# A change to a kernel

A Trainium2 kernel in raw Bass for eight cores. Each change is traced through the code before it is run; then its result is given, and at the end why.

## The inputs

From the reference program:

~~~python
D_MODEL = 1024
BATCH = 8
SEQ = 4096
DEPTH = 1
CHUNK = 64
D_MIX = D_MODEL
HEAD_DIM = 64
SGU_HEADS = 8
SGU_WIDTH = SGU_HEADS * HEAD_DIM
SGU_BLOCK = 128
FOX_HEADS = 8
FOX_WIDTH = FOX_HEADS * HEAD_DIM
Q_BLOCK = 128
D_FF = 2816
EPS = 1e-6
N_OUT_GROUPS = SGU_HEADS + FOX_HEADS
SPLITS = (SGU_WIDTH, 2 * SGU_WIDTH, 2 * SGU_WIDTH + FOX_WIDTH,
          2 * SGU_WIDTH + 2 * FOX_WIDTH, 2 * SGU_WIDTH + 3 * FOX_WIDTH)
IN_COLS = 2 * SGU_WIDTH + 3 * FOX_WIDTH + FOX_HEADS
def setup_inputs(seed: int = 0) -> dict:
    key = jax.random.key(seed)
    ks = jax.random.split(key, 24)
    n = lambda k, shape, s: jax.random.normal(k, shape, jnp.float32) * s
    L = DEPTH
    return {
        "x": jax.random.normal(ks[0], (BATCH, SEQ, D_MODEL), jnp.float32),
        "ffn1_norm_g": 1.0 + n(ks[1], (L, D_MODEL), 0.02),
        "ffn1_w1": n(ks[2], (L, D_MODEL, D_FF), D_MODEL ** -0.5),
        "ffn1_w3": n(ks[3], (L, D_MODEL, D_FF), D_MODEL ** -0.5),
        "ffn1_w2": n(ks[4], (L, D_FF, D_MODEL), D_FF ** -0.5),
        "mix_norm_g": 1.0 + n(ks[5], (L, D_MODEL), 0.02),
        "w_in": n(ks[6], (L, D_MODEL, IN_COLS), D_MODEL ** -0.5),
        "fox_f_bias": 2.0 + n(ks[7], (L, FOX_HEADS), 0.1),
        "sgu_ln_g": 1.0 + n(ks[8], (L, SGU_WIDTH), 0.02),
        "sgu_ln_b": n(ks[9], (L, SGU_WIDTH), 0.02),
        "sgu_w_s": n(ks[10], (L, SGU_HEADS, SGU_BLOCK, SGU_BLOCK), SGU_BLOCK ** -0.5),
        "sgu_b_s": 1.0 + n(ks[11], (L, SGU_HEADS, SGU_BLOCK), 0.1),
        "mix_out_g": 1.0 + n(ks[12], (L, D_MIX), 0.02),
        "w_out": n(ks[13], (L, D_MIX, D_MODEL), D_MIX ** -0.5),
        "ffn2_norm_g": 1.0 + n(ks[14], (L, D_MODEL), 0.02),
        "ffn2_w1": n(ks[15], (L, D_MODEL, D_FF), D_MODEL ** -0.5),
        "ffn2_w3": n(ks[16], (L, D_MODEL, D_FF), D_MODEL ** -0.5),
        "ffn2_w2": n(ks[17], (L, D_FF, D_MODEL), D_FF ** -0.5),
        "final_norm_g": 1.0 + n(ks[18], (D_MODEL,), 0.02),
    }
~~~

## The kernel

This version passes the check below. Parts that the changes do not touch are left out, as marked.

~~~python
import numpy as np
from contextlib import ExitStack
import concourse.bass as bass
import concourse.mybir as mybir
from concourse.bass_utils import run_bass_kernel_spmd
F32 = mybir.dt.float32
BF16 = mybir.dt.bfloat16
AF = mybir.ActivationFunctionType
ALU = mybir.AluOpType
AX = mybir.AxisListType
D = 1024
DFF = 2816
NFF = 22
# ... lines 14 to 21 stand in the diff
    def __init__(self, nc):
        def sem(name):
            return nc.alloc_semaphore("F_s_" + name)
        self.cst, self.ident = sem("cst"), sem("ident")
        self.wg, self.w2 = [sem("wg0"), sem("wg1")], sem("w2")
        self.xin = [sem("xin0"), sem("xin1")]
        self.xr = [sem("xr%d" % i) for i in range(NX)]
        self.st = [sem("st%d" % i) for i in range(NX)]
        self.sq, self.std, self.rstd, self.hbf = sem("sq"), sem("std"), sem("rstd"), sem("hbf")
        self.tp, self.hT = sem("tp"), sem("hT")
        self.pa, self.pb, self.sil, self.aT = sem("pa"), sem("pb"), sem("sil"), sem("aT")
        self.py, self.xadd = sem("py"), sem("xadd")
        self.sq2, self.std2, self.rstd2, self.fin = sem("sq2"), sem("std2"), sem("rstd2"), sem("fin")
def ffn_phase(nc, F, S, src, dst, gd, w1d, w3d, w2d, identd, epsd, fgd, ph):
    NT = S // 512
    NSUB = S // 128
# ... lines 38 to 41 left out
    with ExitStack() as es:
        def sb(name, shape, dt):
            return es.enter_context(nc.sbuf_tensor("%s_%s" % (ph, name), shape, dt))
        def ps(name, shape, dt):
            return es.enter_context(nc.psum_tensor("%s_%s" % (ph, name), shape, dt))
# ... lines 47 to 49 left out
        xin = [sb("xin%d" % i, [128, D], F32) for i in range(2)]
        hbf = [sb("hbf%d" % i, [128, D], BF16) for i in range(2)]
        ssq = sb("ssq", [128, NSUB], F32)
        std = sb("std", [128, NSUB], F32)
        rstd = sb("rstd", [128, NSUB], F32)
        hT = sb("hT", [128, 8, 512], BF16)
        ident = sb("ident", [128, 128], BF16)
        gfm = sb("gfm", [128, 8], F32)
        eps = sb("eps", [128, 1], F32)
# ... lines 59 to 67 left out
        tp = [ps("tp%d" % i, [128, 8, 128], BF16) for i in range(2)]
        pa = [ps("pa%d" % i, [128, 512], F32) for i in range(2)]
        pb = [ps("pb%d" % i, [128, 512], F32) for i in range(2)]
        py = [ps("py%d" % i, [128, 512], F32) for i in range(2)]
        s_cst, s_ident, s_wg, s_w2 = F.cst, F.ident, F.wg, F.w2
        s_xin, s_xr, s_st = F.xin, F.xr, F.st
        s_sq, s_std, s_rstd, s_hbf, s_tp, s_hT = F.sq, F.std, F.rstd, F.hbf, F.tp, F.hT
# ... lines 75 to 77 left out
        def sp_prog(e):
# ... lines 79 to 82 left out
            def load_x(g):
                if g >= 2:
                    e.wait_ge(s_hbf, g - 1)
                e.dma_start(out=xin[g % 2][:, :], in_=src[(g - g0) * 128:(g - g0 + 1) * 128, :]).then_inc(s_xin[g % 2], 16)
# ... lines 87 to 119 left out
        def pe_prog(e):
            def transposes(g):
                e.wait_ge(s_hbf, g + 1)
                if g >= 2:
                    e.wait_ge(s_hT, g - 1)
                for k in range(8):
                    ins = e.transpose(out=tp[g % 2][:, k, :], in_=hbf[g % 2][:, k * 128:(k + 1) * 128], identity=ident[:, :])
                ins.then_inc(s_tp, 1)
# ... lines 128 to 167 left out
            def norm(g):
                e.wait_ge(s_xin[g % 2], 16 * (g // 2 + 1))
                if g >= 2:
                    e.wait_ge(s_tp, g - 1)
                e.activation(out=hbf[g % 2][:, :], in_=xin[g % 2][:, :], func=AF.Square,
                             accum_out=ssq[:, g - g0:g - g0 + 1]).then_inc(s_sq, 1)
                e.wait_ge(s_sq, g + 1)
                e.activation(out=std[:, g - g0:g - g0 + 1], in_=ssq[:, g - g0:g - g0 + 1], func=AF.Sqrt, scale=1.0 / D,
                             bias=eps[:, 0:1]).then_inc(s_std, 1)
# ... lines 177 to 203 left out
        def dve_prog(e):
            def norm(g):
                e.wait_ge(s_std, g + 1)
                e.reciprocal(out=rstd[:, g - g0:g - g0 + 1], in_=std[:, g - g0:g - g0 + 1]).then_inc(s_rstd, 1)
                e.wait_ge(s_rstd, g + 1)
                e.tensor_scalar(out=hbf[g % 2][:, :], in0=xin[g % 2][:, :], scalar1=rstd[:, g - g0:g - g0 + 1], scalar2=None,
                                op0=ALU.mult).then_inc(s_hbf, 1)
            def evac(g):
                s = g % 4
                e.wait_ge(s_tp, g + 1)
                e.tensor_tensor(out=hT[:, :, s * 128:(s + 1) * 128], in0=tp[g % 2][:, :, :],
                                in1=gfm[:, :].unsqueeze(2).to_broadcast([128, 8, 128]), op=ALU.mult).then_inc(s_hT, 1)
# ... lines 216 to 257 left out
def b0_phase(nc, dr, Wo, wsT, B2c):
    with ExitStack() as es:
        def sb(name, shape, dt):
            return es.enter_context(nc.sbuf_tensor("B0_" + name, shape, dt))
        def sem(name):
            return nc.alloc_semaphore("B0_s_" + name)
# ... lines 264 to 267 left out
        lnb = sb("lnb", [128, 8, 64], F32)
# ... lines 269 to 271 left out
        prs = es.enter_context(nc.psum_tensor("B0_prs", [128, 8], F32))
        s_ld, s_wo, s_ws, s_prs, s_rs, s_b2 = sem("ld"), sem("wo"), sem("ws"), sem("prs"), sem("rs"), sem("b2")
        def sp_prog(e):
# ... lines 275 to 278 left out
            e.dma_start(out=lnb[:, :, :], in_=dr["lnb"].rearrange("p (h c) -> p h c", c=64)).then_inc(s_ld, 16)
            e.dma_start(out=bsT[:, :], in_=dr["bsT"]).then_inc(s_ld, 16)
            e.wait_ge(s_ld, 96)
        def dve_prog(e):
            e.wait_ge(s_ld, 96)
            for kc in range(8):
                e.tensor_scalar(out=Wo[:, kc, :], in0=wost[:, kc, :], scalar1=ogfm[:, kc:kc + 1], scalar2=None,
                                op0=ALU.mult).then_inc(s_wo, 1)
            e.memset(onesb[:, :], 1.0).then_inc(s_ws, 1)
            e.tensor_tensor(out=wsT[:, :, :], in0=wsf[:, :, :], in1=smk[:, :].unsqueeze(1).to_broadcast([128, 8, 128]),
                            op=ALU.mult).then_inc(s_ws, 1)
# ... lines 290 to 292 left out
            e.tensor_tensor(out=B2c[:, :, :], in0=lnb[:, :, :], in1=rs[:, :].unsqueeze(2).to_broadcast([128, 8, 64]),
                            op=ALU.mult).then_inc(s_b2, 1)
            e.wait_ge(s_b2, 1)
            e.tensor_tensor(out=B2c[:, :, :], in0=B2c[:, :, :], in1=bsT[:, :].unsqueeze(2).to_broadcast([128, 8, 64]),
                            op=ALU.add).then_inc(s_b2, 1)
            e.wait_ge(s_b2, 2)
            e.wait_ge(s_wo, 8)
        def pe_prog(e):
            e.wait_ge(s_ws, 2)
            for h in range(8):
                ins = mm(e, prs[:, h:h + 1], wsT[:, h, :], onesb[:, 0:1], True, True)
            ins.then_inc(s_prs, 1)
        with nc.Block() as block:
# ... lines 306 to 314 stand in the diff
        def ps(name, shape, dt):
            return es.enter_context(nc.psum_tensor("B1_" + name, shape, dt))
# ... lines 317 to 331 stand in the diff
        one8 = sb("one8", [8, 1], F32)
        qst = sb("qst", [128, 4, 512], BF16)
        kst = sb("kst", [128, 4, 512], BF16)
        vst = sb("vst", [128, 4, 4, 192], BF16)
        yst = sb("yst", [128, 4, 512], BF16)
        augq = sb("augq", [8, 6, 512], BF16)
        augk = sb("augk", [8, 6, 512], BF16)
# ... lines 339 to 408 stand in the diff
            e.wait_ge(s_kd, 128 * NCH)
            for q in (s_qa, s_ka, s_vd, s_yd):
# ... lines 411 to 420 stand in the diff
                if g >= 2:
                    e.wait_ge(s_hT, g - 1)
# ... lines 423 to 569 stand in the diff
                    ys = slice((y % 4) * 128, (y % 4 + 1) * 128)
# ... lines 571 to 611 stand in the diff
                        e.wait_ge(s_ka, 16 * c)
# ... lines 613 to 688 stand in the diff
            block.vector(dve_prog)
            block.gpsimd(pool_prog)
            block.sync(sp_prog)
def wpart_slots(NCH):
    at, tail = {}, {}
    for c in range(NCH):
        left = 32 if c > 0 else 0
        nxt = 0
        for h in range(8):
# ... lines 698 to 707 left out
def b2_phase(nc, S, x1, x2, qTd, kTd, vd, ysTd, dr, Wo):
    NCH = S // 512
    NSUB = S // 128
    NV = NSUB // 8
    NU = 8 * NCH
    with ExitStack() as es:
        def sb(name, shape, dt):
            return es.enter_context(nc.sbuf_tensor("B2_" + name, shape, dt))
        def ps(name, shape, dt):
            return es.enter_context(nc.psum_tensor("B2_" + name, shape, dt))
        def sem(name):
            return nc.alloc_semaphore("B2_s_" + name)
# ... lines 720 to 726 left out
        X = [sb("X%d" % i, [128, 512], BF16) for i in range(2)]
# ... lines 728 to 737 left out
        s_cst, s_zq, s_zk = sem("cst"), sem("zq"), sem("zk")
# ... lines 739 to 743 left out
        s_S, s_P, s_PV, s_O = sem("S"), sem("P"), sem("PV"), sem("O")
# ... lines 745 to 893 left out
        def dve_prog(e):
# ... lines 895 to 917 left out
            for u in range(NU):
# ... lines 919 to 932 left out
                e.tensor_tensor(out=X[u % 2][:, :], in0=Ocp[u % 2][:, :], in1=Ocp[u % 2][:, :], op=ALU.mult).then_inc(s_X, 1)
# ... lines 934 to 942 left out
def build_nc(S=4096):
    nc = bass.Bass("TRN2", target_bir_lowering=False)
    NSUB = S // 128
# ... lines 946 to 951 left out
    f1w1 = din("f1w1", [128, 8, DFF])
    f1w3 = din("f1w3", [128, 8, DFF])
    f1w2 = din("f1w2", [128, NFF, D])
    f2g = din("f2g", [128, 8])
    f2w1 = din("f2w1", [128, 8, DFF])
    f2w3 = din("f2w3", [128, 8, DFF])
    f2w2 = din("f2w2", [128, NFF, D])
    fg = din("fg", [128, D])
# ... lines 960 to 966 stand in the diff
    out = nc.dram_tensor("out", [S, D], F32, kind="ExternalOutput").ap()
    x1 = dint("x1s", [S, D], F32)
    x2 = dint("x2s", [S, D], F32)
    qTd = dint("qTd", [8, 70, S], BF16)
    kTd = dint("kTd", [8, 70, S], BF16)
    vd = dint("vd", [NSUB, 128, 768], BF16)
    ysTd = dint("ysTd", [512, S], BF16)
    F = FfnSems(nc)
    ffn_phase(nc, F, S, x, x1, f1g, f1w1, f1w3, f1w2, ident, epsd, None, "A")
    with ExitStack() as es:
        Wo = es.enter_context(nc.sbuf_tensor("Wo", [128, 8, D], BF16))
        wsT = es.enter_context(nc.sbuf_tensor("wsT", [128, 8, 128], BF16))
        B2c = es.enter_context(nc.sbuf_tensor("B2c", [128, 8, 64], F32))
# ... lines 980 to 984 left out
def fm(v, n):
    return np.ascontiguousarray(np.asarray(v, np.float32).reshape(n, 128).T)
def wl(w, n):
    w = np.asarray(w, np.float32)
    return np.ascontiguousarray(w.reshape(n, 128, w.shape[1]).transpose(1, 0, 2))
def make_inmaps(inp, S, ncores):
# ... lines 991 to 995 left out
    b2b = np.zeros((128, 128), np.float32)
    b2b[64:, 64:] = 1.0 / 64
    b2b[:64, 64:] = EPS / 64
    shared = {
        "f1g": fm(g("ffn1_norm_g")[0], 8), "f1w1": wl(g("ffn1_w1")[0], 8), "f1w3": wl(g("ffn1_w3")[0], 8),
        "f1w2": wl(g("ffn1_w2")[0], NFF),
        "f2g": fm(g("ffn2_norm_g")[0], 8), "f2w1": wl(g("ffn2_w1")[0], 8), "f2w3": wl(g("ffn2_w3")[0], 8),
        "f2w2": wl(g("ffn2_w2")[0], NFF),
# ... lines 1004 to 1010 stand in the diff
        "ws": np.ascontiguousarray(g("sgu_w_s")[0].transpose(2, 0, 1)),
        "bsT": np.ascontiguousarray(g("sgu_b_s")[0].T),
        "og": fm(g("mix_out_g")[0], 8), "wo": wl(g("w_out")[0], 8),
        "nmask": -30000.0 * (pi[:, None] > pi[None, :]).astype(np.float32),
        "smask": ((pi[None, :] // 64) >= (pi[:, None] // 64)).astype(np.float32),
        "b2a": b2a, "b2b": b2b,
    }
    xs = g("x")
# ... lines 1019 to 1025 left out
def kernel(**inputs):
    S = 4096
# ... lines 1028 to 1035 left out
~~~

## The check

Each version is built for the chip and then run in the instruction-level simulator with its race detector on. The run must end, and the outputs must be finite and agree with the reference within bounds. A version can fail by a data race, a semaphore race, a deadlock, NaN or inf, wrong values, a read of memory that it has not written, or a refusal by the build. The simulator fills memory that was never written with NaN and refuses most reads of bytes that still belong to an earlier tile.

## Change 1, to the kernel above

~~~diff
--- before.py
+++ after.py
@@ -14,8 +14,6 @@
 NX = 3
 EPS = 1e-6
 INC = 2568
-GC1 = 0.044715
-GC2 = 1.5957691216057308
 def mm(e, out, lhsT, rhs, first, last):
     return e.matmul(out, lhsT=lhsT, rhs=rhs, start=first, stop=last)
 class FfnSems:
@@ -306,9 +304,14 @@
             block.tensor(pe_prog)
             block.vector(dve_prog)
             block.sync(sp_prog)
+NSLOT = 21
+def sub_at(T, off, NCH):
+    c, r = divmod(T - off, NSLOT)
+    return 4 * c + r // 2 if 0 <= c < NCH and r in (0, 2, 4, 6) else None
 def b1_phase(nc, S, src, qTd, kTd, vd, ysTd, dr, wsT, B2c):
     NCH = S // 512
     NSUB = S // 128
+    TEND = NSLOT * NCH + 12
     with ExitStack() as es:
         def sb(name, shape, dt):
             return es.enter_context(nc.sbuf_tensor("B1_" + name, shape, dt))
@@ -317,15 +320,16 @@
         def sem(name):
             return nc.alloc_semaphore("B1_s_" + name)
         Win = sb("Win", [128, 8, INC], BF16)
-        xin = [sb("xin%d" % i, [128, D], F32) for i in range(2)]
+        xin = [sb("xin%d" % i, [128, D], F32) for i in range(4)]
         hbf = [sb("hbf%d" % i, [128, D], BF16) for i in range(2)]
+        sqj = sb("sqj", [128, D], BF16)
         ssq = sb("ssq", [128, NSUB], F32)
-        std = sb("std", [128, NSUB], F32)
+        ms = sb("ms", [128, NSUB], F32)
         rstd = sb("rstd", [128, NSUB], F32)
+        mhalf = sb("mhalf", [128, 8], F32)
         hT2 = [sb("hT%d" % i, [128, 8, 512], BF16) for i in range(2)]
         ident = sb("ident", [128, 128], BF16)
-        gfm = sb("gfm", [128, 8], F32)
-        eps = sb("eps", [128, 1], F32)
+        gbc = sb("gbc", [128, D], F32)
         lng = sb("lng", [128, 512], F32)
         fb = sb("fb", [8, 1], F32)
         nfb = sb("nfb", [8, 1], F32)
@@ -339,70 +343,77 @@
         ef = sb("ef", [8, 512], F32)
         lf = sb("lf", [8, 512], F32)
         Fc = [sb("Fc%d" % i, [8, 512], F32) for i in range(2)]
-        tmpU = [sb("tmpU%d" % i, [128, 512], F32) for i in range(3)]
-        tmpV = [sb("tmpV%d" % i, [128, 512], F32) for i in range(3)]
-        gu = [sb("gu%d" % i, [128, 512], F32) for i in range(3)]
-        gv = [sb("gv%d" % i, [128, 512], F32) for i in range(3)]
-        nbf = [sb("nbf%d" % i, [128, 8, 64], BF16) for i in range(3)]
+        gu = [sb("gu%d" % i, [128, 512], F32) for i in range(4)]
+        gv = [sb("gv%d" % i, [128, 512], F32) for i in range(2)]
+        t1 = [sb("t1%d" % i, [128, 512], F32) for i in range(2)]
+        nbf = [sb("nbf%d" % i, [128, 8, 64], BF16) for i in range(2)]
+        yb = [sb("yb%d" % i, [128, 512], F32) for i in range(2)]
+        yy = [sb("yy%d" % i, [128, 512], F32) for i in range(3)]
+        ysq = [sb("ysq%d" % i, [128, 512], F32) for i in range(2)]
         yn = [sb("yn%d" % i, [128, 512], BF16) for i in range(2)]
-        vsum, vssq, mu, m2, var, sdv, rstdv, nmr = [sb(n, [128, NSUB], F32) for n in
-                                                    ("vsum", "vssq", "mu", "m2", "var", "sdv", "rstdv", "nmr")]
+        bst = sb("bst", [128, 6], F32)
+        mv = sb("mv", [128, NSUB, 2], F32)
+        lv = sb("lv", [128, NSUB], F32)
+        lr = sb("lr", [128, NSUB], F32)
         gss = sb("gss", [128, NSUB, 8], F32)
-        gsd = sb("gsd", [128, NSUB, 8], F32)
+        gm = sb("gm", [128, NSUB, 8], F32)
         gr = sb("gr", [128, NSUB, 8], F32)
         tp = [ps("tp%d" % i, [128, 8, 128], BF16) for i in range(2)]
-        pA = [ps("pA%d" % i, [128, 512], F32) for i in range(2)]
-        pB = [ps("pB%d" % i, [128, 512], F32) for i in range(2)]
+        pP = [ps("pP%d" % i, [128, 512], F32) for i in range(4)]
         pM = ps("pM", [128, 8, 64], F32)
         pT = ps("pT", [128, 4, 128], BF16)
-        s_cst, s_ident, s_win, s_init = sem("cst"), sem("ident"), sem("win"), sem("init")
-        s_xin = [sem("xin0"), sem("xin1")]
-        s_sq, s_std, s_rstd, s_hbf, s_tp, s_hT = sem("sq"), sem("std"), sem("rstd"), sem("hbf"), sem("tp"), sem("hT")
-        s_qk, s_q, s_k = sem("qk"), sem("q"), sem("k")
+        s_cst, s_ident, s_init = sem("cst"), sem("ident"), sem("init")
+        s_win = [sem("win%d" % i) for i in range(4)]
+        s_xin = [sem("xin%d" % i) for i in range(4)]
+        s_sq, s_ms, s_rstd, s_hbf, s_tp, s_hT = sem("sq"), sem("ms"), sem("rstd"), sem("hbf"), sem("tp"), sem("hT")
+        s_grp, s_ev, s_k = sem("grp"), sem("ev"), sem("k")
         s_qd, s_kd, s_qa, s_ka, s_vd, s_yd = sem("qd"), sem("kd"), sem("qa"), sem("ka"), sem("vd"), sem("yd")
-        s_f, s_ef, s_lf, s_F, s_Fx, s_aug = sem("f"), sem("ef"), sem("lf"), sem("F"), sem("Fx"), sem("aug")
-        s_pv, s_v = sem("pv"), sem("v")
-        s_pu, s_pvv = sem("pu"), sem("pvv")
-        s_tU, s_tV, s_cU, s_cV, s_sU, s_sV = sem("tU"), sem("tV"), sem("cU"), sem("cV"), sem("sU"), sem("sV")
-        s_gu, s_gv = sem("gu"), sem("gv")
-        s_vssq, s_mu, s_m2, s_var, s_sdv, s_rv, s_nmr, s_nbf = [sem(n) for n in
-                                                               ("vssq", "mu", "m2", "var", "sdv", "rv", "nmr", "nbf")]
-        s_mix, s_y1, s_y2, s_y3, s_y4, s_gss, s_gsd, s_gr, s_yn = [sem(n) for n in
-                                                                   ("mix", "y1", "y2", "y3", "y4", "gss", "gsd", "gr", "yn")]
+        s_lf, s_F, s_Fx, s_aug = sem("lf"), sem("F"), sem("Fx"), sem("aug")
+        s_bst, s_mv, s_t1, s_lv, s_lr, s_nbf = [sem(n) for n in ("bst", "mv", "t1", "lv", "lr", "nbf")]
+        s_mix, s_yb, s_yy, s_ysq, s_gss, s_gm, s_gr, s_yn = [sem(n) for n in
+                                                            ("mix", "yb", "yy", "ysq", "gss", "gm", "gr", "yn")]
         s_yT, s_yst = sem("yT"), sem("yst")
         def v3(t):
             return t[:, :].rearrange("p (h c) -> p h c", c=64)
+        def ev_upto(c, i):
+            return 17 * c + (i + 1 if i < 4 else i - 3)
         def sp_prog(e):
-            for t, d in ((gfm, dr["mg"]), (eps, dr["epsc"]), (lng, dr["lng"]), (fb, dr["fb"])):
-                e.dma_start(out=t[:, :], in_=d).then_inc(s_cst, 16)
+            e.dma_start(out=gbc[:, :], in_=dr["mgb"]).then_inc(s_cst, 16)
+            e.dma_start(out=lng[:, :], in_=dr["lng"]).then_inc(s_cst, 16)
+            e.dma_start(out=fb[:, :], in_=dr["fb"]).then_inc(s_cst, 16)
             def load_x(g):
-                if g >= 2:
-                    e.wait_ge(s_hbf, g - 1)
-                e.dma_start(out=xin[g % 2][:, :], in_=src[g * 128:(g + 1) * 128, :]).then_inc(s_xin[g % 2], 16)
+                if g >= 4:
+                    e.wait_ge(s_hbf, g - 3)
+                e.dma_start(out=xin[g % 4][:, :], in_=src[g * 128:(g + 1) * 128, :]).then_inc(s_xin[g % 4], 16)
             for g in range(4):
                 load_x(g)
-            for t in range(NSUB + 3):
-                c, s = divmod(t, 4)
-                if t < NSUB:
-                    if s == 0:
-                        cs = slice(c * 512, (c + 1) * 512)
-                        e.wait_ge(s_q, 4 * c + 4)
-                        e.wait_ge(s_k, 4 * c + 4)
-                        for h in range(8):
-                            r0 = (h % 2) * 64
-                            e.dma_start(out=qTd[h, 0:64, cs], in_=qst[r0:r0 + 64, h // 2, :]).then_inc(s_qd, 16)
-                            e.dma_start(out=kTd[h, 0:64, cs], in_=kst[r0:r0 + 64, h // 2, :]).then_inc(s_kd, 16)
-                        e.wait_ge(s_v, 8 * c + 8)
-                        e.dma_start(out=vd[c * 4:(c + 1) * 4].rearrange("j p f -> p j f"),
-                                    in_=vst[:, :, :, :].rearrange("p s j f -> p s (j f)")).then_inc(s_vd, 16)
-                        e.wait_ge(s_aug, 4 * c + 4)
-                        e.dma_start(out=qTd[:, 64:70, cs], in_=augq[:, :, :]).then_inc(s_qa, 16)
-                        e.dma_start(out=kTd[:, 64:70, cs], in_=augk[:, :, :]).then_inc(s_ka, 16)
-                    if c + 1 < NCH:
-                        load_x(t + 4)
-                if t >= 3 and (t - 3) % 4 == 3:
-                    cy = (t - 3) // 4
-                    e.wait_ge(s_yst, 4 * cy + 4)
+            for T in range(TEND):
+                c, i = divmod(T, NSLOT)
+                cs = slice(c * 512, (c + 1) * 512)
+                if c + 1 < NCH and i in (1, 2, 3, 4):
+                    load_x(4 * c + 3 + i)
+                if c < NCH and i == 5:
+                    e.wait_ge(s_ev, ev_upto(c, 3))
+                    for h in range(8):
+                        r0 = (h % 2) * 64
+                        e.dma_start(out=qTd[h, 0:64, cs], in_=qst[r0:r0 + 64, h // 2, :]).then_inc(s_qd, 16)
+                if c < NCH and i == 9:
+                    e.wait_ge(s_k, 4 * c + 4)
+                    for h in range(8):
+                        r0 = (h % 2) * 64
+                        e.dma_start(out=kTd[h, 0:64, cs], in_=kst[r0:r0 + 64, h // 2, :]).then_inc(s_kd, 16)
+                if c < NCH and i == 13:
+                    e.wait_ge(s_ev, ev_upto(c, 12))
+                    e.dma_start(out=vd[c * 4:(c + 1) * 4].rearrange("j p f -> p j f"),
+                                in_=vst[:, :, :, :].rearrange("p s j f -> p s (j f)")).then_inc(s_vd, 16)
+                if c < NCH and i == 15:
+                    e.wait_ge(s_aug, 4 * c + 4)
+                    e.dma_start(out=qTd[:, 64:70, cs], in_=augq[:, :, :]).then_inc(s_qa, 16)
+                    e.dma_start(out=kTd[:, 64:70, cs], in_=augk[:, :, :]).then_inc(s_ka, 16)
+                y = sub_at(T, 25, NCH)
+                if y is not None and y % 4 == 3:
+                    cy = y // 4
+                    e.wait_ge(s_yst, y + 1)
                     e.dma_start(out=ysTd.rearrange("(kc p) n -> p kc n", p=128)[:, :, cy * 512:(cy + 1) * 512],
                                 in_=yst[:, :, :]).then_inc(s_yd, 16)
             e.wait_ge(s_qd, 128 * NCH)
@@ -411,10 +422,38 @@
                 e.wait_ge(q, 16 * NCH)
         def pool_prog(e):
             e.dma_start(out=ident[:, :], in_=dr["ident"]).then_inc(s_ident, 16)
-            for k in range(8):
-                for p in range(2):
-                    cs = slice(p * 1284, (p + 1) * 1284)
-                    e.dma_start(out=Win[:, k, cs], in_=dr["win"][:, k, cs]).then_inc(s_win, 16)
+            for n, (a, b) in enumerate(((1024, 1536), (1536, 2048), (2048, 2568), (0, 1024))):
+                e.dma_start(out=Win[:, :, a:b], in_=dr["win"][:, :, a:b]).then_inc(s_win[n], 16)
+            e.memset(mhalf[:, :], -0.5).then_inc(s_init, 1)
+            e.wait_ge(s_init, 7)
+            def norm(g):
+                gc = slice(g, g + 1)
+                e.wait_ge(s_sq, g + 1)
+                e.tensor_scalar(out=ms[:, gc], in0=ssq[:, gc], scalar1=1.0 / D, scalar2=EPS, op0=ALU.mult,
+                                op1=ALU.add).then_inc(s_ms, 1)
+                e.wait_ge(s_ms, g + 1)
+                e.tensor_tensor(out=rstd[:, gc], in0=ms[:, gc], in1=mhalf[:, 0:1], op=ALU.pow).then_inc(s_rstd, 1)
+            for g in range(4):
+                norm(g)
+            for T in range(TEND):
+                c, i = divmod(T, NSLOT)
+                y = sub_at(T, 21, NCH)
+                if y is not None:
+                    e.wait_ge(s_gss, y + 1)
+                    e.tensor_scalar(out=gm[:, y, :], in0=gss[:, y, :], scalar1=1.0 / 64, scalar2=EPS, op0=ALU.mult,
+                                    op1=ALU.add).then_inc(s_gm, 1)
+                    e.wait_ge(s_gm, y + 1)
+                    e.tensor_tensor(out=gr[:, y, :], in0=gm[:, y, :], in1=mhalf[:, :], op=ALU.pow).then_inc(s_gr, 1)
+                if c + 1 < NCH and i in (4, 6, 8, 10):
+                    norm(4 * c + 4 + (i - 4) // 2)
+                y = sub_at(T, 15, NCH)
+                if y is not None:
+                    yc = slice(y, y + 1)
+                    e.wait_ge(s_mv, y + 1)
+                    e.tensor_scalar(out=lv[:, yc], in0=mv[:, y, 1:2], scalar1=EPS, scalar2=1.0, op0=ALU.add,
+                                    op1=ALU.mult).then_inc(s_lv, 1)
+                    e.wait_ge(s_lv, y + 1)
+                    e.tensor_tensor(out=lr[:, yc], in0=lv[:, yc], in1=mhalf[:, 0:1], op=ALU.pow).then_inc(s_lr, 1)
         def pe_prog(e):
             def transposes(g):
                 e.wait_ge(s_hbf, g + 1)
@@ -423,147 +462,112 @@
                 for k in range(8):
                     ins = e.transpose(out=tp[g % 2][:, k, :], in_=hbf[g % 2][:, k * 128:(k + 1) * 128], identity=ident[:, :])
                 ins.then_inc(s_tp, 1)
+            def group(c, i):
+                G = NSLOT * c + i
+                hT, bank = hT2[c % 2], pP[G % 4]
+                if G >= 4:
+                    cp, ip = divmod(G - 4, NSLOT)
+                    if 4 <= ip < 8:
+                        e.wait_ge(s_k, 4 * cp + ip - 3)
+                    else:
+                        e.wait_ge(s_ev, ev_upto(cp, ip))
+                if i == 0:
+                    e.wait_ge(s_hT, 4 * c + 4)
+                if c == 0 and i in (0, 4, 8, 13):
+                    e.wait_ge(s_win[{0: 0, 4: 1, 8: 2, 13: 3}[i]], 16)
+                for k in range(8):
+                    if i < 8:
+                        ins = mm(e, bank[:, :], Win[:, k, 1024 + i * 128:1152 + i * 128], hT[:, k, :], k == 0, k == 7)
+                    elif i == 8:
+                        ins = mm(e, bank[0:8, :], Win[:, k, 2560:2568], hT[:, k, :], k == 0, k == 7)
+                    elif i < 13:
+                        ss = slice((i - 9) * 128, (i - 8) * 128)
+                        ins = mm(e, bank[:, :], hT[:, k, ss], Win[:, k, 2048:2560], k == 0, k == 7)
+                    else:
+                        s, uv = divmod(i - 13, 2)
+                        ss = slice(s * 128, (s + 1) * 128)
+                        ins = mm(e, bank[:, :], hT[:, k, ss], Win[:, k, uv * 512:(uv + 1) * 512], k == 0, k == 7)
+                ins.then_inc(s_grp, 1)
             e.wait_ge(s_ident, 16)
             for g in range(4):
                 transposes(g)
-            for t in range(NSUB + 3):
-                c, s = divmod(t, 4)
-                if t < NSUB and s == 0:
-                    hT = hT2[c % 2]
-                    e.wait_ge(s_hT, 4 * c + 4)
-                    if c == 0:
-                        e.wait_ge(s_win, 256)
-                    for j in range(8):
-                        if j >= 2 or c > 0:
-                            if j == 0:
-                                e.wait_ge(s_ef, c)
-                                e.wait_ge(s_k, 4 * c - 1)
-                            elif j == 1:
-                                e.wait_ge(s_k, 4 * c)
-                            elif j < 6:
-                                e.wait_ge(s_q, 4 * c + j - 1)
-                            else:
-                                e.wait_ge(s_k, 4 * c + j - 5)
-                        for k in range(8):
-                            ins = mm(e, pB[j % 2][:, :], Win[:, k, 1024 + j * 128:1152 + j * 128], hT[:, k, :], k == 0, k == 7)
-                        ins.then_inc(s_qk, 1)
-                    e.wait_ge(s_k, 4 * c + 3)
-                    for k in range(8):
-                        ins = mm(e, pB[0][0:8, :], Win[:, k, 2560:2568], hT[:, k, :], k == 0, k == 7)
-                    ins.then_inc(s_f, 1)
-                    for j in range(4):
-                        if j >= 2:
-                            e.wait_ge(s_v, 8 * c + 2 * (j - 1))
-                        elif c > 0 and j == 0:
-                            e.wait_ge(s_gu, t)
-                        elif c > 0:
-                            e.wait_ge(s_gv, t)
-                        for k in range(8):
-                            ins = mm(e, pA[j % 2][:, :], hT[:, k, j * 128:(j + 1) * 128], Win[:, k, 2048:2560], k == 0, k == 7)
-                        ins.then_inc(s_pv, 1)
-                if 0 <= t - 2 < NSUB:
-                    y = t - 2
+            for T in range(TEND):
+                c, i = divmod(T, NSLOT)
+                if c < NCH:
+                    group(c, i)
+                if c + 1 < NCH and i in (8, 10, 12, 14):
+                    transposes(4 * c + 4 + (i - 8) // 2)
+                y = sub_at(T, 18, NCH)
+                if y is not None:
                     e.wait_ge(s_nbf, y + 1)
                     if y >= 1:
-                        e.wait_ge(s_y1, y)
+                        e.wait_ge(s_yb, y)
                     for h in range(8):
-                        ins = mm(e, pM[:, h, :], wsT[:, h, :], nbf[y % 3][:, h, :], True, True)
+                        ins = mm(e, pM[:, h, :], wsT[:, h, :], nbf[y % 2][:, h, :], True, True)
                     ins.then_inc(s_mix, 1)
-                if t < NSUB:
-                    hT = hT2[c % 2]
-                    if s == 0:
-                        e.wait_ge(s_v, 8 * c + 6)
-                    else:
-                        e.wait_ge(s_gu, t)
-                    for k in range(8):
-                        ins = mm(e, pA[0][:, :], hT[:, k, s * 128:(s + 1) * 128], Win[:, k, 0:512], k == 0, k == 7)
-                    ins.then_inc(s_pu, 1)
-                    if s == 0:
-                        e.wait_ge(s_v, 8 * c + 8)
-                    else:
-                        e.wait_ge(s_gv, t)
-                    for k in range(8):
-                        ins = mm(e, pA[1][:, :], hT[:, k, s * 128:(s + 1) * 128], Win[:, k, 512:1024], k == 0, k == 7)
-                    ins.then_inc(s_pvv, 1)
-                if 0 <= t - 3 < NSUB:
-                    y = t - 3
+                y = sub_at(T, 24, NCH)
+                if y is not None:
                     e.wait_ge(s_yn, y + 1)
                     if y >= 1:
                         e.wait_ge(s_yst, y)
                     for kc in range(4):
                         ins = e.transpose(out=pT[:, kc, :], in_=yn[y % 2][:, kc * 128:(kc + 1) * 128], identity=ident[:, :])
                     ins.then_inc(s_yT, 1)
-                if t < NSUB and c + 1 < NCH:
-                    transposes(t + 4)
         def act_prog(e):
             def norm(g):
-                e.wait_ge(s_xin[g % 2], 16 * (g // 2 + 1))
-                if g >= 2:
-                    e.wait_ge(s_tp, g - 1)
-                e.activation(out=hbf[g % 2][:, :], in_=xin[g % 2][:, :], func=AF.Square,
-                             accum_out=ssq[:, g:g + 1]).then_inc(s_sq, 1)
-                e.wait_ge(s_sq, g + 1)
-                e.activation(out=std[:, g:g + 1], in_=ssq[:, g:g + 1], func=AF.Sqrt, scale=1.0 / D,
-                             bias=eps[:, 0:1]).then_inc(s_std, 1)
-            e.wait_ge(s_cst, 64)
-            e.wait_ge(s_init, 6)
+                e.wait_ge(s_xin[g % 4], 16 * (g // 4 + 1))
+                if g >= 1:
+                    e.wait_ge(s_sq, g)
+                e.activation(out=sqj[:, :], in_=xin[g % 4][:, :], func=AF.Square, accum_out=ssq[:, g:g + 1]).then_inc(s_sq, 1)
+            def evac(c, i):
+                G = NSLOT * c + i
+                bank = pP[G % 4]
+                if i == 0 and c > 0:
+                    e.wait_ge(s_qd, 128 * c)
+                if i == 8 and c > 0:
+                    e.wait_ge(s_Fx, 2 * c)
+                if i == 9 and c > 0:
+                    e.wait_ge(s_vd, 16 * c)
+                e.wait_ge(s_grp, G + 1)
+                if i < 4:
+                    e.activation(out=qst[:, i, :], in_=bank[:, :], func=AF.Copy, scale=0.125).then_inc(s_ev, 1)
+                elif i == 8:
+                    e.activation(out=ef[:, :], in_=bank[0:8, :], func=AF.Exp, scale=-1.0, bias=nfb[:, 0:1]).then_inc(s_ev, 1)
+                    e.wait_ge(s_ev, ev_upto(c, 8))
+                    e.activation(out=lf[:, :], in_=ef[:, :], func=AF.Ln, bias=one8[:, 0:1]).then_inc(s_lf, 1)
+                elif i < 13:
+                    pv4 = bank[:, :].rearrange("p (j hh d) -> p j hh d", hh=2, d=64)
+                    e.activation(out=vst[:, i - 9, :, 0:64], in_=pv4[:, :, 0, :], func=AF.Copy)
+                    e.activation(out=vst[:, i - 9, :, 128:192], in_=pv4[:, :, 1, :], func=AF.Copy).then_inc(s_ev, 1)
+                else:
+                    s, uv = divmod(i - 13, 2)
+                    g = 4 * c + s
+                    if uv == 0:
+                        if g >= 4:
+                            e.wait_ge(s_yy, g - 3)
+                        e.activation(out=gu[g % 4][:, :], in_=bank[:, :], func=AF.Gelu_apprx_tanh).then_inc(s_ev, 1)
+                    else:
+                        if g >= 2:
+                            e.wait_ge(s_t1, g - 1)
+                        e.activation(out=gv[g % 2][:, :], in_=bank[:, :], func=AF.Gelu_apprx_tanh).then_inc(s_ev, 1)
+            e.wait_ge(s_cst, 48)
+            e.wait_ge(s_init, 7)
             for g in range(4):
                 norm(g)
-            for t in range(NSUB + 3):
-                c, s = divmod(t, 4)
-                if t < NSUB and s == 0:
-                    if c > 0:
-                        e.wait_ge(s_qd, 128 * c)
-                    for j in range(4):
-                        e.wait_ge(s_qk, 8 * c + j + 1)
-                        e.activation(out=qst[:, j, :], in_=pB[j % 2][:, :], func=AF.Copy, scale=0.125).then_inc(s_q, 1)
-                    e.wait_ge(s_f, c + 1)
-                    if c > 0:
-                        e.wait_ge(s_Fx, 2 * c)
-                    e.activation(out=ef[:, :], in_=pB[0][0:8, :], func=AF.Exp, scale=-1.0, bias=nfb[:, 0:1]).then_inc(s_ef, 1)
-                    e.wait_ge(s_ef, c + 1)
-                    e.activation(out=lf[:, :], in_=ef[:, :], func=AF.Ln, bias=one8[:, 0:1]).then_inc(s_lf, 1)
-                    if c > 0:
-                        e.wait_ge(s_vd, 16 * c)
-                    for j in range(4):
-                        e.wait_ge(s_pv, 4 * c + j + 1)
-                        pv4 = pA[j % 2][:, :].rearrange("p (j hh d) -> p j hh d", hh=2, d=64)
-                        e.activation(out=vst[:, j, :, 0:64], in_=pv4[:, :, 0, :], func=AF.Copy).then_inc(s_v, 1)
-                        e.activation(out=vst[:, j, :, 128:192], in_=pv4[:, :, 1, :], func=AF.Copy).then_inc(s_v, 1)
-                if t < NSUB and c + 1 < NCH:
-                    norm(t + 4)
-                if 0 <= t - 1 < NSUB:
-                    y = t - 1
-                    w, yc = y % 3, slice(y, y + 1)
-                    e.wait_ge(s_gv, y + 1)
-                    e.activation(out=tmpV[w][:, :], in_=gv[w][:, :], func=AF.Square,
-                                 accum_out=vssq[:, yc]).then_inc(s_vssq, 1)
-                    e.wait_ge(s_var, y + 1)
-                    e.activation(out=sdv[:, yc], in_=var[:, yc], func=AF.Sqrt, bias=eps[:, 0:1]).then_inc(s_sdv, 1)
-                    if y >= 3:
-                        e.wait_ge(s_mix, y - 2)
-                    e.wait_ge(s_nmr, y + 1)
-                    e.activation(out=nbf[w][:, :, :], in_=v3(gv[w]), func=AF.Identity, scale=rstdv[:, yc],
-                                 bias=nmr[:, yc]).then_inc(s_nbf, 1)
-                if 0 <= t - 2 < NSUB:
-                    y = t - 2
-                    e.wait_ge(s_gss, y + 1)
-                    e.activation(out=gsd[:, y, :], in_=gss[:, y, :], func=AF.Sqrt, scale=1.0 / 64,
-                                 bias=eps[:, 0:1]).then_inc(s_gsd, 1)
-                if t < NSUB:
-                    w = t % 3
-                    e.wait_ge(s_pu, t + 1)
-                    if t >= 3:
-                        e.wait_ge(s_yn, t - 2)
-                    e.activation(out=tmpU[w][:, :], in_=pA[0][:, :], func=AF.Square, scale=float(np.sqrt(GC1))).then_inc(s_tU, 1)
-                    e.wait_ge(s_pvv, t + 1)
-                    e.activation(out=tmpV[w][:, :], in_=pA[1][:, :], func=AF.Square, scale=float(np.sqrt(GC1))).then_inc(s_tV, 1)
-                    e.wait_ge(s_cU, t + 1)
-                    e.activation(out=tmpU[w][:, :], in_=tmpU[w][:, :], func=AF.Sigmoid, scale=GC2).then_inc(s_sU, 1)
-                    e.wait_ge(s_cV, t + 1)
-                    e.activation(out=tmpV[w][:, :], in_=tmpV[w][:, :], func=AF.Sigmoid, scale=GC2).then_inc(s_sV, 1)
-                if 0 <= t - 3 < NSUB:
-                    y = t - 3
+            for T in range(TEND):
+                c, i = divmod(T, NSLOT)
+                if c < NCH and not 4 <= i < 8:
+                    evac(c, i)
+                if c + 1 < NCH and i in (4, 6, 8, 10):
+                    norm(4 * c + 4 + (i - 4) // 2)
+                y = sub_at(T, 20, NCH)
+                if y is not None:
+                    e.wait_ge(s_yy, y + 1)
+                    if y >= 2:
+                        e.wait_ge(s_gss, y - 1)
+                    e.activation(out=ysq[y % 2][:, :], in_=yy[y % 3][:, :], func=AF.Square).then_inc(s_ysq, 1)
+                y = sub_at(T, 25, NCH)
+                if y is not None:
                     e.wait_ge(s_yT, y + 1)
                     if y % 4 == 0 and y > 0:
                         e.wait_ge(s_yd, 16 * (y // 4))
@@ -571,41 +575,70 @@
                     e.activation(out=yst[:, :, ys], in_=pT[:, :, :], func=AF.Copy).then_inc(s_yst, 1)
         def dve_prog(e):
             def norm(g):
-                e.wait_ge(s_std, g + 1)
-                e.reciprocal(out=rstd[:, g:g + 1], in_=std[:, g:g + 1]).then_inc(s_rstd, 1)
                 e.wait_ge(s_rstd, g + 1)
-                e.tensor_scalar(out=hbf[g % 2][:, :], in0=xin[g % 2][:, :], scalar1=rstd[:, g:g + 1], scalar2=None,
-                                op0=ALU.mult).then_inc(s_hbf, 1)
+                if g >= 2:
+                    e.wait_ge(s_tp, g - 1)
+                e.scalar_tensor_tensor(out=hbf[g % 2][:, :], in0=xin[g % 4][:, :], scalar=rstd[:, g:g + 1], in1=gbc[:, :],
+                                       op0=ALU.mult, op1=ALU.mult).then_inc(s_hbf, 1)
             def evac(g):
                 s = g % 4
                 e.wait_ge(s_tp, g + 1)
-                e.tensor_tensor(out=hT2[(g // 4) % 2][:, :, s * 128:(s + 1) * 128], in0=tp[g % 2][:, :, :],
-                                in1=gfm[:, :].unsqueeze(2).to_broadcast([128, 8, 128]), op=ALU.mult).then_inc(s_hT, 1)
+                e.tensor_copy(out=hT2[(g // 4) % 2][:, :, s * 128:(s + 1) * 128], in_=tp[g % 2][:, :, :]).then_inc(s_hT, 1)
             e.memset(vst[:, :, :, :], 1.0).then_inc(s_init, 1)
             e.memset(augq[:, :, :], 1.0).then_inc(s_init, 1)
             e.memset(augk[:, :, :], 1.0).then_inc(s_init, 1)
             e.memset(Fc[1][:, :], 0.0).then_inc(s_init, 1)
             e.memset(one8[:, :], 1.0).then_inc(s_init, 1)
-            e.wait_ge(s_cst, 64)
+            e.wait_ge(s_cst, 48)
             e.tensor_scalar(out=nfb[:, :], in0=fb[:, :], scalar1=-1.0, scalar2=None, op0=ALU.mult).then_inc(s_init, 1)
-            e.wait_ge(s_init, 6)
+            e.wait_ge(s_init, 7)
             for g in range(4):
                 norm(g)
                 evac(g)
-            for t in range(NSUB + 3):
-                c, s = divmod(t, 4)
-                if t < NSUB and s == 0:
-                    if c > 0:
+            for T in range(TEND):
+                c, i = divmod(T, NSLOT)
+                if c < NCH and 4 <= i < 8:
+                    if i == 4 and c > 0:
                         e.wait_ge(s_kd, 128 * c)
-                    for j in range(4, 8):
-                        e.wait_ge(s_qk, 8 * c + j + 1)
-                        e.tensor_copy(out=kst[:, j - 4, :], in_=pB[j % 2][:, :]).then_inc(s_k, 1)
+                    e.wait_ge(s_grp, T + 1)
+                    e.tensor_copy(out=kst[:, i - 4, :], in_=pP[T % 4][:, :]).then_inc(s_k, 1)
+                y = sub_at(T, 17, NCH)
+                if y is not None:
+                    e.wait_ge(s_lr, y + 1)
+                    if y >= 2:
+                        e.wait_ge(s_mix, y - 1)
+                    e.tensor_scalar(out=nbf[y % 2][:, :, :], in0=v3(t1[y % 2]), scalar1=lr[:, y:y + 1], scalar2=None,
+                                    op0=ALU.mult).then_inc(s_nbf, 1)
+                y = sub_at(T, 19, NCH)
+                if y is not None:
+                    e.wait_ge(s_mix, y + 1)
+                    e.tensor_tensor(out=v3(yb[y % 2]), in0=pM[:, :, :], in1=B2c[:, :, :], op=ALU.add).then_inc(s_yb, 1)
+                    e.wait_ge(s_yb, y + 1)
+                    e.tensor_tensor(out=yy[y % 3][:, :], in0=yb[y % 2][:, :], in1=gu[y % 4][:, :], op=ALU.mult).then_inc(s_yy, 1)
+                y = sub_at(T, 21, NCH)
+                if y is not None:
+                    e.wait_ge(s_ysq, y + 1)
+                    e.tensor_reduce(out=gss[:, y, :], in_=v3(ysq[y % 2]), axis=AX.X, op=ALU.add).then_inc(s_gss, 1)
+                y = sub_at(T, 23, NCH)
+                if y is not None:
+                    e.wait_ge(s_gr, y + 1)
+                    if y >= 2:
+                        e.wait_ge(s_yT, y - 1)
+                    e.tensor_tensor(out=v3(yn[y % 2]), in0=v3(yy[y % 3]), in1=gr[:, y, :].unsqueeze(2).to_broadcast([128, 8, 64]),
+                                    op=ALU.mult).then_inc(s_yn, 1)
+                if c + 1 < NCH and i in (7, 9, 11, 13):
+                    norm(4 * c + 4 + (i - 7) // 2)
+                if c + 1 < NCH and i in (9, 11, 13, 15):
+                    evac(4 * c + 4 + (i - 9) // 2)
+                if c < NCH and i == 10:
                     fcc, fpp = Fc[c % 2], Fc[1 - c % 2]
                     e.wait_ge(s_lf, c + 1)
                     if c > 0:
                         e.wait_ge(s_F, c)
                     e.tensor_tensor_scan(out=fcc[:, :], data0=one8[:, 0:1].to_broadcast([8, 512]), data1=lf[:, :],
                                          initial=fpp[:, 511:512], op0=ALU.mult, op1=ALU.subtract).then_inc(s_F, 1)
+                if c < NCH and i == 11:
+                    fcc = Fc[c % 2]
                     e.wait_ge(s_F, c + 1)
                     if c > 0:
                         e.wait_ge(s_qa, 16 * c)
@@ -613,76 +646,27 @@
                     e.tensor_copy(out=augq[:, 0, :], in_=fcc[:, :]).then_inc(s_aug, 1)
                     e.wait_ge(s_aug, 4 * c + 1)
                     e.tensor_tensor(out=ef[:, :], in0=fcc[:, :], in1=augq[:, 0, :], op=ALU.subtract).then_inc(s_Fx, 1)
+                if c < NCH and i == 12:
                     e.wait_ge(s_Fx, 2 * c + 1)
                     e.tensor_copy(out=augq[:, 1, :], in_=ef[:, :]).then_inc(s_aug, 1)
                     e.wait_ge(s_aug, 4 * c + 2)
                     e.tensor_tensor(out=lf[:, :], in0=ef[:, :], in1=augq[:, 1, :], op=ALU.subtract).then_inc(s_Fx, 1)
+                if c < NCH and i == 14:
                     e.wait_ge(s_Fx, 2 * c + 2)
                     e.tensor_copy(out=augq[:, 2, :], in_=lf[:, :]).then_inc(s_aug, 1)
                     e.wait_ge(s_aug, 4 * c + 3)
                     e.tensor_scalar(out=augk[:, 3:6, :], in0=augq[:, 0:3, :], scalar1=-1.0, scalar2=None,
                                     op0=ALU.mult).then_inc(s_aug, 1)
-                if t < NSUB and c + 1 < NCH:
-                    norm(t + 4)
-                if 0 <= t - 1 < NSUB:
-                    y = t - 1
-                    yc = slice(y, y + 1)
-                    e.tensor_scalar(out=mu[:, yc], in0=vsum[:, yc], scalar1=1.0 / 512, scalar2=None,
-                                    op0=ALU.mult).then_inc(s_mu, 1)
-                    e.wait_ge(s_mu, y + 1)
-                    e.tensor_tensor(out=m2[:, yc], in0=mu[:, yc], in1=mu[:, yc], op=ALU.mult).then_inc(s_m2, 1)
-                    e.wait_ge(s_m2, y + 1)
-                    e.wait_ge(s_vssq, y + 1)
-                    e.scalar_tensor_tensor(out=var[:, yc], in0=vssq[:, yc], scalar=1.0 / 512, in1=m2[:, yc],
-                                           op0=ALU.mult, op1=ALU.subtract).then_inc(s_var, 1)
-                    e.wait_ge(s_sdv, y + 1)
-                    e.reciprocal(out=rstdv[:, yc], in_=sdv[:, yc]).then_inc(s_rv, 1)
-                    e.wait_ge(s_rv, y + 1)
-                    e.scalar_tensor_tensor(out=nmr[:, yc], in0=mu[:, yc], scalar=-1.0, in1=rstdv[:, yc],
-                                           op0=ALU.mult, op1=ALU.mult).then_inc(s_nmr, 1)
-                if 0 <= t - 2 < NSUB:
-                    y = t - 2
-                    w = y % 3
-                    e.wait_ge(s_mix, y + 1)
-                    e.tensor_tensor(out=v3(tmpU[w]), in0=pM[:, :, :], in1=v3(lng), op=ALU.mult).then_inc(s_y1, 1)
-                    e.wait_ge(s_y1, y + 1)
-                    e.tensor_tensor(out=v3(tmpU[w]), in0=v3(tmpU[w]), in1=B2c[:, :, :], op=ALU.add).then_inc(s_y2, 1)
-                    e.wait_ge(s_y2, y + 1)
-                    e.tensor_tensor(out=tmpU[w][:, :], in0=tmpU[w][:, :], in1=gu[w][:, :], op=ALU.mult).then_inc(s_y3, 1)
-                    e.wait_ge(s_y3, y + 1)
-                    e.tensor_tensor(out=tmpV[w][:, :], in0=tmpU[w][:, :], in1=tmpU[w][:, :], op=ALU.mult).then_inc(s_y4, 1)
-                    e.wait_ge(s_y4, y + 1)
-                    e.tensor_reduce(out=gss[:, y, :], in_=v3(tmpV[w]), axis=AX.X, op=ALU.add).then_inc(s_gss, 1)
-                if t < NSUB:
-                    w = t % 3
-                    e.wait_ge(s_tU, t + 1)
-                    e.scalar_tensor_tensor(out=tmpU[w][:, :], in0=tmpU[w][:, :], scalar=1.0, in1=pA[0][:, :],
-                                           op0=ALU.add, op1=ALU.mult).then_inc(s_cU, 1)
-                    e.wait_ge(s_tV, t + 1)
-                    e.scalar_tensor_tensor(out=tmpV[w][:, :], in0=tmpV[w][:, :], scalar=1.0, in1=pA[1][:, :],
-                                           op0=ALU.add, op1=ALU.mult).then_inc(s_cV, 1)
-                if 0 <= t - 2 < NSUB:
-                    y = t - 2
-                    w = y % 3
-                    e.wait_ge(s_gsd, y + 1)
-                    e.reciprocal(out=gr[:, y, :], in_=gsd[:, y, :]).then_inc(s_gr, 1)
-                    e.wait_ge(s_gr, y + 1)
-                    if y >= 2:
-                        e.wait_ge(s_yT, y - 1)
-                    e.tensor_tensor(out=v3(yn[y % 2]), in0=v3(tmpU[w]), in1=gr[:, y, :].unsqueeze(2).to_broadcast([128, 8, 64]),
-                                    op=ALU.mult).then_inc(s_yn, 1)
-                if t < NSUB:
-                    w, gc = t % 3, slice(t, t + 1)
-                    e.wait_ge(s_sU, t + 1)
-                    e.tensor_tensor(out=gu[w][:, :], in0=pA[0][:, :], in1=tmpU[w][:, :], op=ALU.mult).then_inc(s_gu, 1)
-                    e.wait_ge(s_sV, t + 1)
-                    if t >= 3:
-                        e.wait_ge(s_nbf, t - 2)
-                    e.scalar_tensor_tensor(out=gv[w][:, :], in0=pA[1][:, :], scalar=1.0, in1=tmpV[w][:, :],
-                                           op0=ALU.mult, op1=ALU.mult, accum_out=vsum[:, gc]).then_inc(s_gv, 1)
-                    e.wait_ge(s_gv, t + 1)
-                if t < NSUB and c + 1 < NCH:
-                    evac(t + 4)
+                y = sub_at(T, 15, NCH)
+                if y is not None:
+                    cy, sy = divmod(y, 4)
+                    e.wait_ge(s_ev, ev_upto(cy, 14 + 2 * sy))
+                    e.bn_stats(out=bst[:, :], in_=gv[y % 2][:, :]).then_inc(s_bst, 1)
+                    e.wait_ge(s_bst, y + 1)
+                    e.bn_aggr(out=mv[:, y, :], in_=bst[:, :]).then_inc(s_mv, 1)
+                    e.wait_ge(s_mv, y + 1)
+                    e.scalar_tensor_tensor(out=t1[y % 2][:, :], in0=gv[y % 2][:, :], scalar=mv[:, y, 0:1], in1=lng[:, :],
+                                           op0=ALU.subtract, op1=ALU.mult).then_inc(s_t1, 1)
         with nc.Block() as block:
             block.tensor(pe_prog)
             block.scalar(act_prog)
@@ -960,7 +944,7 @@
     ident = din("ident", [128, 128])
     epsd = din("epsc", [128, 1])
     dr = {"ident": ident, "epsc": epsd}
-    for nm, shp in (("mg", [128, 8]), ("win", [128, 8, INC]), ("fb", [8, 1]), ("lng", [128, 512]), ("lnb", [128, 512]),
+    for nm, shp in (("mgb", [128, D]), ("win", [128, 8, INC]), ("fb", [8, 1]), ("lng", [128, 512]), ("lnb", [128, 512]),
                     ("ws", [128, 8, 128]), ("bsT", [128, 8]), ("og", [128, 8]), ("wo", [128, 8, D]),
                     ("nmask", [128, 128]), ("smask", [128, 128]), ("b2a", [128, 128]), ("b2b", [128, 128])):
         dr[nm] = din(nm, shp)
@@ -1004,7 +988,7 @@
         "fg": np.ascontiguousarray(np.broadcast_to(g("final_norm_g")[None, :], (128, D))),
         "ident": np.eye(128, dtype=np.float32),
         "epsc": np.full((128, 1), EPS, np.float32),
-        "mg": fm(g("mix_norm_g")[0], 8), "win": wl(g("w_in")[0], 8),
+        "mgb": np.ascontiguousarray(np.broadcast_to(g("mix_norm_g")[0][None, :], (128, D))), "win": wl(g("w_in")[0], 8),
         "fb": np.ascontiguousarray(g("fox_f_bias")[0].reshape(8, 1)),
         "lng": np.ascontiguousarray(np.broadcast_to(g("sgu_ln_g")[0][None, :], (128, 512))),
         "lnb": np.ascontiguousarray(np.broadcast_to(g("sgu_ln_b")[0][None, :], (128, 512))),
~~~

### Trace

1. Hunks in order.
- Constants `GC1`, `GC2` go.
- `sub_at`, `NSLOT = 21` and `TEND = 21*NCH+12` arrive.
- SBUF: `xin` goes to 4 slots; new `sqj`, `ms`, `mhalf`, `gbc`, `t1`, `yb`, `yy`, `ysq`, `bst`, `mv`, `lv`, `lr`, `gm`; `gu` to 4, `gv` and `nbf` to 2; `tmpU`/`tmpV` go.
- PSUM: `pP` (4 banks) replaces `pA`/`pB`.
- Semaphores: `s_ev`, `s_grp`, four `s_win`, four `s_xin`.
- SP, Pool, PE, ACT and DVE programs are rewritten by slot. Pool now computes the rsqrt steps.
- Input `mg` becomes `mgb` [128, 1024], in both `din` and the map.

2. Space. PSUM: `tp` 2 + `pP` 4 + `pM` 1 + `pT` 1 = 8 banks, each tile 2 KiB. SBUF: Win 41088, xin 16384, hT 16384, the gu to ysq group 32768, augq/augk 12288, outer Wo/wsT/B2c 20480; with the rest about 185000 bytes, under about 208 KiB. Closed.

3. Counting in `ev_upto`. ACT increments `s_ev` at i = 0..3 (4), 8 (1), 9..12 (4), 13..20 (8): 17 per chunk. i=3 gives 17c+4, i=8 gives 17c+5, i=12 gives 17c+9, i=20 gives 17c+17. All agree. DVE covers i=4..7 with `s_k`, and `4 * cp + ip - 3` gives 4cp+1 at ip=4. Closed.

4. Banks. `group` uses `pP[G % 4]`, and for G>=4 waits for the evacuation of G-4. G=8 waits `s_k` 1 (i=4); G=12 waits `s_ev` 5 (i=8); G=21 (c=1, i=0) waits for ip=17, `s_ev` 14, and bank 21%4=1=17%4. DVE reads `pP[T % 4]` with T=G. Each bank has one reader engine per group, so no collision arises.

5. V evacuation. The first `vst` copy has no increment; only the second does. Could SP's DMA or the next matmul on the bank overtake the first? The Trainium skill states that the ScalarE queue is strict FIFO. It does not spell out the completion order of two ACTIVATEs, but they run through one pipeline, and 17c+9 at i=12 follows eight such copies. Some residual doubt remains about how the detector models this; no overtaking path is visible.

6. Weights. Win pieces: 1024–1536 for i=0..3, 1536–2048 for i=4..7, 2048–2568 for i=8..12, 0–1024 for i=13 on. The waits `{0: 0, 4: 1, 8: 2, 13: 3}` match. Each semaphore carries one DMA of 16. The DMA casts, and it is issued from Pool, as the Trainium skill's DMA page requires.

7. Norm chain. ACT Square → `s_sq` → Pool `ms`, `rstd` → `s_rstd` → DVE `hbf`. `xin[g%4]` is refilled after `s_hbf` g-3, i.e. after hbf(g-4), which follows the ACT read through Pool. `hbf[g%2]` waits `s_tp` g-1, and `tp` waits `s_hT` g-1. `sqj` is ordered by `s_sq`. For c=0: load at i=1..4, ACT and Pool at 4,6,8,10, DVE norm at 7,9,11,13, PE at 8,10,12,14, evac at 9,11,13,15; each follows its producer. The hT buffer for c+1 is rewritten after `s_tp`, whose PE increment follows all groups of c-1.

8. `s_init`: DVE gives 6 and Pool 1, and every wait is for 7, the total, so different subsets cannot meet it. DVE issues its six before waiting and Pool its memset before waiting; no cycle. `mhalf` is written before any pow. GpSimd touches only SBUF here, and each core reads its own partitions.

9. SGU chain for y=0: gv evacuated at T=14; bn_stats/bn_aggr/t1 at 15; Pool lv/lr at 15; nbf at 17; mix at 18; yb/yy at 19; ysq at 20; gss on DVE, then Pool gm/gr, at 21; yn at 23; yT at 24; yst at 25. Within one T, Pool handles gss (y-3) before lv (y), and DVE does sub 21 before sub 15, the same order. Every wait points to an earlier T or to a part of the same T that does not depend back. The last yst is at 25+21(NCH-1)+6 = 21NCH+10 < TEND. No deadlock.

10. Reuse. gu[g%4] waits `s_yy` g-3. gv[g%2] waits `s_t1` g-1, and t1 follows bn_stats on DVE. nbf waits `s_mix` y-1; pM waits `s_yb` y; ysq waits `s_gss` y-1; yn waits `s_yT` y-1; pT waits `s_yst` y.
t1(y) overwrites what nbf(y-2) read: DVE has meanwhile waited `s_mix` y-1, behind that nbf.
yy(3) at T=25 overwrites yy(0), read by ACT (covered by `s_ysq`) and by yn(0) at T=23. DVE issues yb(3) after yn(0) and waits `s_yb` 4 before yy(3). The Trainium skill says the next VectorE op starts only when the pipe empties unless not held, and that its queue is strict FIFO. With that wait for `s_yb` 4, the read by yn(0) has no path to overlap the write by yy(3).

11. Forget-gate scratch. ACT's Ln of chunk c+1 overwrites `lf`, read by DVE at i=14 of c, while ACT waits only `s_Fx` 2(c+1). Is that read ordered? ACT also waits `s_grp` for (c+1, 8); PE there waits `s_k` 4(c+1)+1, which DVE increments after its own `e.wait_ge(s_aug, 4 * c + 3)`. Closed. `ef` is covered by `s_Fx` 2c.

12. DMA staging. qst waits `s_qd` 128c, kst `s_kd` 128c, vst `s_vd` 16c at i=9, yst `s_yd`. SP's yst wait falls at T=31+21cy, after that chunk's loads for the next, so SP does not starve ACT.

13. Arithmetic. The gain in `gbc` moves from feature-major to token-major before the transpose: same product. `lng` moves before the position mix; it depends only on column, so it commutes. bn_stats over 512 into 6 and bn_aggr into 2 give mean and variance. `Gelu_apprx_tanh` is the function of which the old Square/Sigmoid code with 0.044715 was the expanded form. Pow with -0.5 on positive mean plus EPS is finite.

14. Legality. DVE inputs all start at partition 0, with at most one PSUM tensor each. The Trainium skill does not say whether GpSimd accepts `pow`; the table-set list names gelu_apprx_tanh. These are the open build risks.

15. Weighing: no certain fault was met. The riskiest access is the `lf` overwrite, closed by `e.wait_ge(s_k, 4 * cp + ip - 3)`; next is the unsignalled `vst` copy. The forecast is a pass, with the remaining doubt in Pool's pow and in that copy.

Verdict before the run: it passes the check (chance of passing: 77 in 100).

### Result

The version failed with a data race.

~~~text
RaceCondition: Single-core race (core 0)
READ(B1_t10) without proper synchronization with prior op WRITE(B1_t10) which is DVE instruction #385, but this READ is only synchronized with DVE instructions through #384.
Prior Instruction I-10001 : DVE TensorScalarPtr out=[dt.float32@B1_t10_set:[[512, 128], [1, 512]]] in=[dt.float32@B1_gv0_set:[[512, 128], [1, 512]], dt.float32@B1_mv_set:[[64, 128], [1, 1]], dt.float32@B1_lng_set:[[512, 128], [1, 512]]] op0=AluOpType.subtract reverse0=False op1=AluOpType.mult reverse1=False apply_transpose=False is_tensor_scalar_addr=False is_scalar_tensor_tensor=True is_tensor_tensor_scan=False negate_second_output=False  update:S[B1_s_t1]++1
Current Instruction I-10003 : DVE TensorScalarPtr out=[dt.bfloat16@B1_nbf0_set:[[512, 128], [1, 512]]] in=[dt.float32@B1_t10_set:[[512, 128], [1, 512]], dt.float32@B1_lr_set:[[32, 128], [1, 1]]] op0=AluOpType.mult reverse0=False op1=AluOpType.bypass reverse1=False apply_transpose=False is_tensor_scalar_addr=False is_scalar_tensor_tensor=False is_tensor_tensor_scan=False negate_second_output=False  update:S[B1_s_nbf]++1
~~~

## Trying a fix

The message names DVE #385, I-10001, as the write of `t10`, and I-10003 as the `nbf0` instruction that reads it; DVE is known complete only through #384. For y=0, `bn_aggr` signals `s_mv`, DVE waits for it and issues the `t1` subtraction and product. Of DVE's increments Pool too waits only for `s_mv` here, then signals `s_lr`. At slot 17, `e.wait_ge(s_lr, y + 1)` therefore proves `mv` and `lr` ready, but says nothing of `t1`. The change's `nbf` line reads `t1` with no `s_t1` wait; ACT alone waits on that semaphore. Queue order does not supply the missing completion. The repair is `s_t1` at y+1 before that read. Waiting there, the only reader, leaves Pool's overlap intact. The other printed same-engine reads of fresh results have a direct or relayed wait.

~~~diff
--- before.py
+++ after.py
@@ -606,4 +606,5 @@
                 if y is not None:
                     e.wait_ge(s_lr, y + 1)
+                    e.wait_ge(s_t1, y + 1)
                     if y >= 2:
                         e.wait_ge(s_mix, y - 1)
~~~

`t1` for y is issued two slots before `nbf` for y and increments `s_t1` to y+1, so the wait covers exactly that write and cannot deadlock. No count or space changes. Reuse of `t1` stays covered: `yb` for y-2 waits on `s_mix` y-1, behind the old `nbf` read. The remaining risk is a later fault hidden by this early stop, in the unsignalled first `vst` copy or in values. Chance of passing: 86 in 100.

The patched version passed the check.

The pass confirms the cause: one added wait on `s_t1` clears the race, and no second fault shows in the check, though the patched version was not run on a chip. The wait cures the fault, since it rests on the completion of the very write that is read. It holds only the `nbf` read, and what DVE issues after it, behind that write, and puts no order between the write and Pool's `lv` and `lr`. No other printed place needs the same mend.

## Why change 1 failed

The deciding rule is in the Trainium skill: VectorE's queue order and its DRAIN do not make a same-engine read-after-write safe. Before the change `nbf` was written by ACT from `gv`, behind ACT's waits on `s_gv` and `s_nmr`; `t1` is new. The skill measured stale reads between consecutive ops; whether this pair, whose read also waits for Pool's chain that starts from `s_mv` beside the `t1` write, goes stale on a chip stays unclear.

The trace in hindsight. Step 9 is where the fault was passed over. It tested the slots of `t1` and `nbf` only for deadlock and order, and did not ask which semaphore carries the one to the other. Step 10 named `s_t1` only for the reuse of `gv`, and treated t1(y) against nbf(y-2) as a write after a read. The write-then-read of `t1` was never taken up.

The printed code showed it: a search of `dve_prog` for `s_t1` finds the increment and no wait, while `s_bst`, `s_mv` and `s_yb` are each waited on by DVE before DVE's dependent op.

Step 10 also leaned on strict FIFO and the pipe emptying to order same-engine accesses, a premise that already fails for a read after a write. For yy(3) against yn(0) it was not needed: the wait for `s_yb` 4 already covers yn(0), which DVE issued before yb(3).

Step 5's doubt about the `vst` copy concerned another place; the patched version keeps that copy without an increment and passes. Step 15 ranked the `lf` overwrite first, and `t1` is not on its list. A slip without effect: step 2 calls each PSUM tile 2 KiB, but `pT` is [128, 4, 128] in BF16, which is 1 KiB per partition; the tiles still fit.

To carry over. When a rewrite gives a VectorE op an input that another VectorE op has just produced, check that an explicit drain, or a direct or relayed wait on the increment of the producer or of a later VectorE op, stands before the read. A semaphore that comes back through another engine covers the instructions up to the one that fed that engine, and none issued after it.
